# A change to a kernel

A Trainium2 kernel in raw Bass. Each change is traced through the code before it is run; then its result is given, and at the end why.

## The inputs

From the reference program:

~~~python
D_MODEL = 2048
BATCH = 1
SEQ = 256
DEPTH = 1
GRID_W = 64
CTX_LEN = 256
RWKV_HEADS = 16
RWKV_HEAD_DIM = 64
RWKV_WIDTH = RWKV_HEADS * RWKV_HEAD_DIM
DECAY_LORA = 96
ICL_LORA = 96
GATE_LORA = 64
RWKV_GN_EPS = 64e-5
GLA_HEADS = 4
GLA_KEY_DIM = 128
GLA_VAL_DIM = 256
GLA_QK_WIDTH = GLA_HEADS * GLA_KEY_DIM
GLA_V_WIDTH = GLA_HEADS * GLA_VAL_DIM
GLA_GATE_LORA = 16
GLA_TAU = 16.0
GLA_CHUNK = 64
GLA_NORM_EPS = 1e-5
D_FF_RAW = -(-8 * D_MODEL // 3)
D_FF = -(-D_FF_RAW // 256) * 256
NORM_EPS = 1e-6
RWKV_SPLITS = (RWKV_WIDTH, RWKV_WIDTH, RWKV_WIDTH, DECAY_LORA, DECAY_LORA, ICL_LORA, ICL_LORA, GATE_LORA)
GLA_SPLITS = (GLA_QK_WIDTH, GLA_QK_WIDTH, GLA_V_WIDTH, GLA_V_WIDTH, GLA_GATE_LORA, GLA_GATE_LORA)
RWKV_IN = sum(RWKV_SPLITS)
MIX_IN = RWKV_IN + sum(GLA_SPLITS)
N_IN = MIX_IN + 2 * D_MODEL
kernel_name = 'hybrid_rwkv7_gla_gated_dit_block'
~~~

The reference program's inputs, by name, type and shape:

~~~text
x: float32 [1, 256, 2048]
c: float32 [1, 2048]
ctx: float32 [1, 256, 2048]
c_ctx: float32 [2048]
ada_w: float32 [1, 2048, 12288]
ada_b: float32 [1, 12288]
norm_pre_mix: float32 [1, 2048]
norm_post_mix: float32 [1, 2048]
norm_pre_ffn: float32 [1, 2048]
norm_post_ffn: float32 [1, 2048]
w_in: float32 [1, 2048, 10720]
shift_mu: float32 [1, 3520]
rwkv_w0: float32 [1, 2, 1024]
rwkv_w2: float32 [1, 2, 96, 1024]
rwkv_a0: float32 [1, 2, 1024]
rwkv_a2: float32 [1, 2, 96, 1024]
rwkv_g2: float32 [1, 64, 1024]
rwkv_k_k: float32 [1, 1024]
rwkv_k_a: float32 [1, 1024]
rwkv_r_k: float32 [1, 16, 64]
rwkv_ln_g: float32 [1, 1024]
rwkv_ln_b: float32 [1, 1024]
w_rwkv_up: float32 [1, 1024, 2048]
gla_alpha_up: float32 [1, 2, 16, 512]
gla_alpha_b: float32 [1, 2, 512]
gla_norm_g: float32 [1, 1024]
w_gla_up: float32 [1, 1024, 2048]
w_out: float32 [1, 2048, 2048]
ffn_w_gate: float32 [1, 2048, 5632]
ffn_w_up: float32 [1, 2048, 5632]
ffn_w_down: float32 [1, 5632, 2048]
~~~

## The kernel

This version passes the check below. Parts that the changes do not touch are left out, as marked.

~~~python
import math
from contextlib import ExitStack
import concourse.bass as bass
from concourse import mybir
D = 2048
SEQ = 256
CTX = 256
GRID_W = 64
GRID_H = SEQ // GRID_W
RH, RD = 16, 64
RW = RH * RD
LORA = 96
GLORA = 64
GH, GK, GV = 4, 128, 256
GQW, GVW = GH * GK, GH * GV
GLR = 16
FF = 5632
P = 128
KT = D // P
TOK = CTX + SEQ
RWKV_IN = 3 * RW + 4 * LORA + GLORA
MIX_IN = RWKV_IN + 2 * GQW + 2 * GVW + 2 * GLR
PAIRS = RW // P
C = 64
NCH = TOK // C
# ... lines 26 to 63 left out
def hybrid_block(nc, A, out):
# ... lines 65 to 87 left out
    shared_d = dram("rwkv_kk_v_scratch", (P, 2 * PAIRS, TOK))
    r_d = dram("rwkv_r_scratch", (P, PAIRS, SEQ))
    dir_d = dram("rwkv_dir_scratch", (2, P, 3 * PAIRS, TOK))
# ... lines 91 to 226 left out
def phase_inputs(nc, A, env):
# ... lines 228 to 248 left out
        q, at = COL[name], 0
# ... lines 250 to 282 left out
    with ExitStack() as st:
        prow = alloc(st, "prow", [P, PROWS, P])
        xt = alloc(st, "xt", [P, 2, D])
# ... lines 286 to 494 left out
def phase_w_in(nc, A, env):
# ... lines 496 to 506 left out
    with ExitStack() as st:
# ... lines 508 to 532 left out
        with nc.Block() as block:
# ... lines 534 to 580 left out
            def _(pool):
# ... lines 582 to 589 left out
                pool.tensor_tensor(hx[:, KH:], b32(h_hi)[:, KH:, CTX:], b32(h_lo)[:, KH:, CTX:], ALU.add).then_inc(s_hx, 1)
            @block.vector
            def _(dve):
                def copy(seg, i, before, g, back=0):
# ... lines 594 to 598 left out
                    if seg[2]:
# ... lines 600 to 603 left out
                        dve.tensor_tensor(stage[:, g, :, CTX:], both[:, :, 0:SEQ], low[:], ALU.add).then_inc(s_evac, 1)
# ... lines 605 to 631 left out
                for n, wide in enumerate(LORA_WIDE):
# ... lines 633 to 635 left out
                    if n == LATE_FOLDS // 2:
                        dve.wait_ge(s_fold, LATE_FOLDS)
                        dve.tensor_tensor(hx[:, 0:KH], b32(h_hi)[:, 0:KH, CTX:], b32(h_lo)[:, 0:KH, CTX:], ALU.add)\
# ... lines 639 to 725 left out
class Gates:
# ... lines 727 to 736 left out
        self.first, self.tiles, self.banks = first, tiles, banks
# ... lines 738 to 747 left out
        at = MIX_IN + P * (self.first + t)
# ... lines 749 to 762 left out
    def copy(self, act, t):
# ... lines 764 to 767 left out
        act.activation(self.stage[:, s], self.banks[t % len(self.banks)][:, 0:SEQ], ACT.Copy).then_inc(self.copied, 1)
    def store(self, eng, t):
        eng.wait_ge(self.copied, t + 1)
        eng.dma_start(self.px[T_GATE + self.first + t, :, CTX:], self.stage[:, t % self.STAGES])\
# ... lines 772 to 775 left out
def phase_rwkv_pre(nc, A, out, env):
    alloc, psum, sem, col, px = (env[k] for k in ("alloc", "psum", "sem", "col", "px"))
    shared_d, r_d, dir_d, post_d = (env[k] for k in ("shared_d", "r_d", "dir_d", "post_d"))
# ... lines 779 to 795 left out
    s_lw, s_u, s_nak, s_kd, s_ks = (sem(f"r_{n}") for n in
# ... lines 797 to 802 left out
    with ExitStack() as st:
# ... lines 804 to 816 left out
        kmix = alloc(st, "kmix", [P, 2, TOK])
# ... lines 818 to 820 left out
        sh = alloc(st, "sh", [P, 3, 2, TOK])
        rr = alloc(st, "rr", [P, 3, SEQ])
        sg = alloc(st, "sg", [P, 2, 2, 2, TOK])
        dr = alloc(st, "dr", [P, 2, 2, 3, TOK])
        u = alloc(st, "u", [P, 2, 2, TOK])
        ks = alloc(st, "ks", [P, 2, SEQ])
# ... lines 827 to 833 left out
        lead, per = 32, (KT * gates.tiles - 32) // PAIRS
        def finished(j):
            return [t for t in range(gates.tiles) if lead + per * j < KT * (t + 1) <= lead + per * (j + 1)]
        with nc.Block() as block:
            @block.sync
            def _(sp):
# ... lines 840 to 845 left out
                def load(j):
# ... lines 847 to 852 left out
                          .then_inc(s_in[j % 2], 16)
                    sp.dma_start(rpad[:, j % 2, 1:SEQ + 1], px[T_R + j, :, CTX:]).then_inc(s_in[j % 2], 16)
                def store(j):
# ... lines 856 to 862 stand in the diff
                    sp.wait_ge(s_kd, 2 * (j + 1))
                    sp.wait_ge(s_lw, 2 * (j + 1))
                    for d in range(2):
                        sp.dma_start(dir_d[d].rearrange("p (a j) t -> p a j t", a=3)[:, :, j, :], dr[:, b, d])\
# ... lines 867 to 875 left out
                for j in range(PAIRS):
                    if j + 2 < PAIRS:
# ... lines 878 to 883 left out
                for b in range(2):
                    sp.wait_ge(s_st[b], 16 * N_ST * PAIRS // 2)
                for n in range(3):
                    sp.wait_ge(s_sh[n], 32 * ((PAIRS + 2 - n) // 3))
            @block.gpsimd
            def _(pool):
# ... lines 890 to 905 left out
                for j in range(PAIRS):
# ... lines 907 to 909 left out
                    for d in range(2):
                        pool.wait_ge(s_sg, 4 * j + 2 * d + 1)
                        pool.tensor_scalar(dr[:, b, d, 0, :], sg[:, b, 0, d, :], -DECAY_TOP, None, ALU.mult)\
                            .then_inc(s_lw, 1)
                        pool.wait_ge(s_sg, 4 * j + 2 * d + 2)
                        if j >= 2:
                            pool.wait_ge(s_kd, 2 * (j - 1))
                        pool.tensor_scalar(u[:, b, d, :], sg[:, b, 1, d, :], col("rwkv_k_a", j), one_minus_ka[:, j:j + 1],
                                           ALU.mult, ALU.add).then_inc(s_u, 1)
                    if j + 2 < PAIRS:
                        neighbours(j + 2)
            @block.scalar
            def _(act):
                act.wait_ge(s_lx, 80)
                for n in range(5):
                    act.activation(lmid[:, n], lpad[:, n, :, 1:SEQ + 1], ACT.Copy,
# ... lines 926 to 931 left out
                def middle(j):
# ... lines 933 to 936 left out
                    for n, m in enumerate((PAIRS + j, 2 * PAIRS + j)):
                        act.activation(mid[:, b, n], pad[:, b, n, :, 1:SEQ + 1], ACT.Copy,
                                       scale=one_minus_mu[:, m:m + 1])
                    act.activation(rmid[:, b, :], rpad[:, b, 1:SEQ + 1], ACT.Copy, scale=one_minus_mu[:, j:j + 1])\
                       .then_inc(s_mk, 1)
                def gate(j):
# ... lines 943 to 945 left out
                    act.activation(post[:, j % 2, 1, :], pgate, ACT.Copy).then_inc(s_post, 1)
                middle(0)
                middle(1)
                for j in range(PAIRS):
# ... lines 950 to 960 left out
                    for d in range(2):
                        for w, name in enumerate(("rwkv_w0", "rwkv_a0")):
                            act.wait_ge(s_z, 4 * j + 2 * d + w + 1)
                            act.activation(sg[:, b, w, d, :], pz[2 * w + d][:], ACT.Sigmoid,
                                           bias=col(name, d * PAIRS + j)).then_inc(s_sg, 1)
# ... lines 966 to 969 left out
                    if j + 2 < PAIRS:
                        middle(j + 2)
                gate(PAIRS - 1)
            @block.tensor
            def _(pe):
# ... lines 975 to 977 left out
                for j in range(PAIRS):
# ... lines 979 to 995 left out
                    pe.matmul(pbonus[:, 0:SEQ], head_ones[:], ks[:, b, :], start=True, stop=True)
                    pe.matmul(pgate[:, 0:SEQ], g2[:, at], lx[0:GLORA, 4, CTX:], start=True, stop=True).then_inc(s_bp, 1)
            @block.vector
            def _(dve):
# ... lines 1000 to 1011 left out
                def mix(j):
# ... lines 1013 to 1018 left out
                    for n, (o, m) in enumerate(((kmix[:, b, :], PAIRS + j), (sh[:, b3, 1, :], 2 * PAIRS + j))):
# ... lines 1020 to 1027 left out
                    dve.tensor_scalar(kx[:, b, :], kmix[:, b, :], col("rwkv_k_k", j), None, ALU.mult).then_inc(s_kx, 1)
                mix(0)
                for j in range(PAIRS):
                    b, b3 = j % 2, j % 3
                    if j + 1 < PAIRS:
                        mix(j + 1)
                    dve.wait_ge(s_ss, j + 1)
                    dve.tensor_scalar(nrm[:, b, :], pss[:], 1e-24, None, ALU.max).then_inc(s_mx, 1)
                    if j >= 2:
# ... lines 1037 to 1048 stand in the diff
                    dve.wait_ge(s_nrm, j + 1)
                    dve.reciprocal(nrm[:, b, :], nrm[:, b, :]).then_inc(s_inv, 1)
                    dve.wait_ge(s_inv, j + 1)
# ... lines 1052 to 1058 stand in the diff
def phase_rwkv_scan(nc, A, out, env, y_sum, yb, raw):
    alloc, psum, sem = (env[k] for k in ("alloc", "psum", "sem"))
    shared_d, r_d, dir_d, yb_d = (env[k] for k in ("shared_d", "r_d", "dir_d", "yb_d"))
    U8 = PAIRS
    GROW = 5
    names = {}
    def sm(name, d):
        if (name, d) not in names:
            names[name, d] = sem(f"s_{name}_{'fb'[d]}")
        return names[name, d]
    with ExitStack() as st:
        masks = alloc(st, "masks", [P, 2, 3 + GROW, C])
        half_eye = alloc(st, "half_eye", [P, U8, C])
        g = alloc(st, "b_gla", [P, U8, SEQ])
        eye = env["ident"]
        def pair_of(name, shape, dt=f32):
# ... lines 1075 to 1081 stand in the diff
        q12 = pair_of("q12", [U8, 2, C])
        first = pair_of("first", [U8, C])
        grown = pair_of("grown", [U8, C])
        turned = pair_of("turned", [U8, C])
        step = pair_of("step", [U8, C])
        cross = pair_of("cross", [U8, C])
        xt = pair_of("xt", [U8, C])
        t2r2 = pair_of("t2r2", [U8, 2, C])
# ... lines 1090 to 1099 stand in the diff
        refs = alloc(st, "refs", [P, 2])
        pa = [psum(st, f"pa{d}", 2 * U8 * C) for d in range(2)]
        pb = [psum(st, f"pb{d}", 2 * U8 * C) for d in range(2)]
        BANK = 512
        gates = env["gates"].begin(st, env, "s", 2 * KT - Gates.SCAN, Gates.SCAN,
                                   [pb[1][:, n * BANK:(n + 1) * BANK] for n in range(2)])
        STRICT, INCL, LOWER, LEVEL = range(4)
        HEAD = [slice(0, C), slice(C, P)]
        def flat(t):
            return t[:].rearrange("p u c -> p (u c)")
        def quads(t):
            return t.rearrange("p (b u) c -> p b u c", b=2)
        def by_parity(t):
            return t.rearrange("p (u b) c -> p b u c", b=2)
        def over_units(t):
            return t.unsqueeze(1).unsqueeze(1).broadcast_to([P, 2, U8 // 2, C])
        def mask(n, d):
            return over_units(masks[:, d, n, :])
        def narrow(p, part=0):
            at = part * (BANK // 2)
            return p[:].rearrange("p (b x) -> p b x", b=2)[:, :, at:at + BANK // 2].rearrange("p b (u c) -> p b u c", c=C)
# ... lines 1121 to 1125 left out
        def by_feature(p, j, h, part=0):
            at = (j % 2) * BANK + part * (BANK // 2) + (j // 2) * C
            return p[HEAD[h], at:at + C]
# ... lines 1129 to 1137 stand in the diff
            return (pb if l % 2 else pa)[d]
        LAST = NCH - 1
        HALVES = [(c, d) for c in range(NCH) for d in range(2)]
        def latent(c):
            return c >= CTX // C
        def first_latent(c):
            return c == CTX // C
        def adds(c):
            return c >= NCH - 2
        def at_token(c, d):
            return (c - 4) * C if d == 0 else (LAST - c) * C
        def run(step):
            def go(name, at, *which):
                if at and name in step:
                    step[name](*at, *which)
            go("prepare", HALVES[0])
            go("forward", HALVES[0])
            for n in range(len(HALVES) + 2):
# ... lines 1156 to 1161 left out
                go("grow", lev, 0)
                go("stage", lev, 1)
                go("rhs", last)
                go("prepare1", now)
                go("grow", lev, 1)
                go("stage", lev, 2)
                go("u", last)
                go("from_state", last)
                go("prepare2", now)
                go("grow", lev, 2)
                go("stage", lev, 3)
                if early:
                    go("prepare", ahead)
                    go("forward", ahead)
                go("output", last)
# ... lines 1177 to 1183 stand in the diff
                go("scores2", now)
                go("grow", lev, 4)
                go("scores3", now)
                go("close", lev)
                go("ends", now)
                go("open", now)
                go("own_part", lev)
                go("tokens", now)
                go("flips", now)
                go("inverse", lev)
                go("flips2", now)
                if not early:
                    go("prepare", ahead)
                    go("forward", ahead)
                go("halve", lev)
        with nc.Block() as block:
            @block.sync
            def _(sp):
                for c, d in HALVES:
                    at = c * C if d == 0 else (LAST + 4 - c if latent(c) else LAST - 4 - c) * C
# ... lines 1204 to 1211 stand in the diff
                        sp.dma_start(masks[:], A["scan_masks"]).then_inc(sm("masks", 0), 16)
                    if c == 2 and d == 0:
                        sp.dma_start(g[:], yb_d).then_inc(sm("gla_in", 0), 16)
# ... lines 1215 to 1228 left out
            def _(dve):
# ... lines 1230 to 1234 left out
                for h in range(2):
                    own = eye[HEAD[h], HEAD[h]]
                    dve.tensor_scalar(half_eye[HEAD[h]], own.unsqueeze(1).broadcast_to([C, U8, C]), 0.5, None, ALU.mult).then_inc(sm("init", 0), 1)
                    for t in cross + first:
                        dve.tensor_copy(t[HEAD[h]], own.unsqueeze(1).broadcast_to([C, U8, C])).then_inc(sm("init", 0), 1)
# ... lines 1240 to 1244 left out
                def prepare(c, d):
                    rev = slice(None, None, -1 if d else 1)
                    dve.wait_ge(sm("in", d), c * 16 + 16)
# ... lines 1248 to 1259 stand in the diff
                    if c:
                        dve.wait_ge(sm("rhs", d), c)
                    dve.tensor_tensor(q12[d][:, :, 0, :], kkv[d][:, 0], decays(d, 1), ALU.mult).then_inc(sm("q1", d), 1)
# ... lines 1263 to 1269 left out
                def turn(c, d, l, src):
                    dve.transpose(turned[d][:], src).then_inc(sm("turned", d), 1)
                    dve.wait_ge(sm("turned", d), c * GROW + (l + 1))
                    dve.tensor_tensor(quads(step[d][:]), quads(turned[d][:]), mask(LEVEL + l, 1 - d), ALU.mult)\
                       .then_inc(sm("step", d), 1)
                def stage(c, d, l):
                    dve.wait_ge(sm("step", d), c * GROW + l)
                    dve.wait_ge(sm("level", d), c * GROW + l)
                    turn(c, d, l, narrow(level(d, l - 1)))
                def scores1(c, d):
# ... lines 1280 to 1284 left out
                    dve.copy_predicated(first[d][:], masks[:, 1 - d, LOWER, :].unsqueeze(1).broadcast_to([P, U8, C])
                                        .bitcast(mybir.dt.uint32), paired(pb[d])[:, :, 0, :])\
                       .then_inc(sm("first", d), 1)
                def scores2(c, d):
                    n = 2 if latent(c) else 1
                    dve.wait_ge(sm("t2r2", d), c + 1)
                    dve.tensor_tensor(t2r2[d][:, :, 0:n, :], paired(pa[d])[:, :, 0:n, :],
                                      masks[:, d, STRICT:STRICT + n, :].unsqueeze(1).broadcast_to([P, U8, n, C]), ALU.mult)\
                       .then_inc(sm("t2", d), 1)
                def scores3(c, d):
                    if latent(c):
                        dve.wait_ge(sm("n", d), c + 1)
                        dve.tensor_tensor(r1[d][:], paired(pb[d])[:, :, 1, :],
                                          masks[:, d, INCL, :].unsqueeze(1).broadcast_to([P, U8, C]), ALU.mult)\
                           .then_inc(sm("r1", d), 1)
# ... lines 1300 to 1313 left out
                def halve(c, d):
                    dve.wait_ge(sm("k", d), c + 1)
                    dve.scalar_tensor_tensor(out=quads(xt[d][:]), in0=narrow(pa[d]), scalar=0.5,
                                             in1=quads(half_eye[:]), op0=ALU.mult, op1=ALU.add)\
                       .then_inc(sm("inverse", d), 1)
                def state(c, d):
                    if c == LAST:
                        return
                    dve.wait_ge(sm("st", d), c + 1)
                    dve.tensor_tensor(by_parity(S[d][:]), by_parity(S[d][:]), narrow(pa[d], 1), ALU.add).then_inc(sm("sadd", d), 1)
                    dve.wait_ge(sm("sadd", d), c + 1)
                    dve.wait_ge(sm("e_end", d), c + 1)
                    dve.tensor_tensor(S[d][:], S[d][:], e_end[d][:].unsqueeze(2).broadcast_to([P, U8, C]), ALU.mult)\
                       .then_inc(sm("S", d), 1)
                def output(c, d):
# ... lines 1329 to 1333 left out
                    dve.tensor_tensor(by_parity(yat), by_parity(yat), narrow(pb[d]), ALU.add).then_inc(sm("ysum", d), 1)
                run(dict(prepare=prepare, prepare1=prepare1, prepare2=prepare2, prepare3=prepare3, stage=stage, scores1=scores1, scores2=scores2, scores3=scores3,
                         close=close, open=open_, halve=halve, state=state, output=output))
            @block.scalar
            def _(act):
                act.wait_ge(sm("init", 0), 16)
                def prepare(c, d):
                    act.wait_ge(sm("b", d), c + 1)
                    if c:
                        act.wait_ge(sm("s12", d), c)
                    act.activation(es[d][:], b[d][:], ACT.Exp, bias=refs[:, 1:2], scale=-1.0).then_inc(sm("es", d), 1)
# ... lines 1345 to 1351 left out
                def ends(c, d):
# ... lines 1353 to 1355 left out
                    act.activation(e_end[d][:].unsqueeze(2), b[d][:, :, last:last + 1], ACT.Exp).then_inc(sm("e_end", d), 1)
                    if (c, d) == (0, 0):
                        gates.copy(act, 0)
                def output(c, d):
                    if not latent(c) or adds(c):
                        return
                    act.wait_ge(sm("y", d), c - 3)
                    yat = y_sum[:, :, at_token(c, d):at_token(c, d) + C]
# ... lines 1364 to 1376 stand in the diff
                    if (c, d, l) == (0, 0, 4):
                        gates.copy(act, 1)
                def close(c, d):
                    act.wait_ge(sm("level", d), c * GROW + GROW)
                    act.activation(quads(grown[d][:]), narrow(level(d, GROW - 1)), ACT.Copy).then_inc(sm("grown", d), 1)
                def rhs_copy(c, d):
                    act.wait_ge(sm("rhs", d), c + 1)
# ... lines 1384 to 1390 stand in the diff
            def _(pool):
                for t in S:
                    pool.memset(t[:], 0.0).then_inc(sm("cleared", 0), 1)
# ... lines 1394 to 1399 left out
            def _(pe):
# ... lines 1401 to 1403 left out
                FOURS = [[(j, 0), (j + 1, 1), (j, 1), (j + 1, 0)] for j in range(0, U8, 2)]
                UNITS = [unit for four in FOURS for unit in four]
                def feat(t, j, h):
                    return t[HEAD[h], j, :]
                def tok(t, j, h):
# ... lines 1409 to 1414 stand in the diff
                    return tok if l % 2 else odd_last
                def scores1(c, d):
                    if (c, d) == (0, 1):
                        pe.wait_ge(gates.copied, Gates.SCAN)
                    pe.wait_ge(sm("q1", d), c + 1)
                    pe.wait_ge(sm("s12", d), c + 1)
# ... lines 1421 to 1425 left out
                        else:
                            pe.wait_ge(sm("ycopy", d), c - 4)
                    n = 2 if latent(c) else 1
# ... lines 1429 to 1435 stand in the diff
                    n = 2 if latent(c) else 1
# ... lines 1437 to 1449 stand in the diff
                    pe.wait_ge(sm("first", d), c + 1)
                    if latent(c):
                        pe.wait_ge(sm("r1", d), c - 3)
# ... lines 1453 to 1462 stand in the diff
                    pe.wait_ge(sm("step", d), c * GROW + (l + 1))
                    if l:
                        pe.wait_ge(sm("grown", d), c * GROW + l)
                    if l == 0:
                        pe.wait_ge(sm("s1t", d), c + 1)
                    if l == 1:
                        pe.wait_ge(sm("s2t", d), c + 1)
                    src, of = (grown, held(l - 1)) if l else (first, tok)
                    for j, h in UNITS:
# ... lines 1472 to 1474 left out
                def inverse(c, d):
# ... lines 1476 to 1478 left out
                    for j, h in UNITS:
                        last = pe.matmul(placed(GROW)(pa[d], j, h), of(cross[d], j, h), of(grown[d], j, h),
                                         start=True, stop=True)
# ... lines 1482 to 1490 stand in the diff
                        pe.wait_ge(sm("S", d), c)
                    pe.wait_ge(sm("own", d), c + 1)
                    for j, h in UNITS:
                        last = pe.matmul(by_token(pb[d], j, h), feat(q12[d][:, :, 0, :], j, h), feat(S[d], j, h), start=False, stop=True, skip_group_check=True)
                    last.then_inc(sm("rhs", d), 1)
                def u_step(c, d):
# ... lines 1497 to 1503 stand in the diff
                        return
                    pe.wait_ge(sm("rhsc", d), c + 1)
                    for j, h in UNITS:
                        last = pe.matmul(by_feature(pb[d], j, h), feat(S[d], j, h), feat(q12[d][:, :, 1, :], j, h), start=j < 2, stop=False, skip_group_check=True)
                    last.then_inc(sm("from_state", d), 1)
                def output(c, d):
                    if not latent(c):
                        return
                    pe.wait_ge(sm("r1", d), c - 3)
# ... lines 1513 to 1548 stand in the diff
    ident, ones, yb_d = (env[k] for k in ("ident", "ones", "yb_d"))
    BT = SEQ // P
    LEVELS = 8
# ... lines 1552 to 1568 left out
    with ExitStack() as st:
# ... lines 1570 to 1579 left out
        vt = alloc(st, "g_vt", [P, 2 * BT, GVW])
# ... lines 1581 to 1584 left out
        kc = alloc(st, "kc", [P, GH, CTX])
        kct = alloc(st, "kct", [P, GH, BT, P])
        S = [alloc(st, f"g_S{d}", [P, GH, GV]) for d in range(2)]
# ... lines 1588 to 1593 left out
        one = alloc(st, "one", [P, 1])
# ... lines 1595 to 1601 left out
        with nc.Block() as block:
            @block.sync
            def _(sp):
# ... lines 1605 to 1614 left out
                sp.dma_start(qr[:], rows(T_GQ, GH, CTX)).then_inc(s_q, 16)
                sp.dma_start(gm[:], A["gla_masks"]).then_inc(s_mask, 16)
                sp.dma_start(gr[:], rows(T_GG, VT, CTX)).then_inc(s_g, 16)
# ... lines 1618 to 1632 left out
            def _(pool):
                pool.wait_ge(s_k, 16)
                pool.tensor_copy(k[:].rearrange("p f (c r) -> p f c r", r=GRID_H), colmajor(kr[:, :, CTX:])).then_inc(s_kp, 1)
                pool.wait_ge(s_v, 16)
                pool.tensor_copy(vp[:].rearrange("p f (c r) -> p f c r", r=GRID_H), colmajor(vr[:, :, CTX:])).then_inc(s_vp, 1)
# ... lines 1638 to 1643 left out
            def _(act):
                for n in range(2 * GH):
# ... lines 1646 to 1648 left out
                    act.activation(zb[d][:, h, 0:CTX], pl[n % 4][:, 0:CTX], ACT.Identity, bias=bias)
                    act.activation(zb[d][:, h, CTX:].rearrange("p (c r) -> p c r", r=GRID_H),
                                   pl[n % 4][:, CTX:].rearrange("p (r c) -> p c r", c=GRID_W), ACT.Identity,
# ... lines 1652 to 1665 left out
                for f in range(GH):
                    act.activation(q[:, f].rearrange("p (c r) -> p c r", r=GRID_H),
                                   qr[:, f].rearrange("p (r c) -> p c r", c=GRID_W), ACT.Copy, scale=float(GK) ** -0.5)
                    act.activation(q_twice[:, f].rearrange("p (c r) -> p c r", r=GRID_H),
                                   qr[:, f].rearrange("p (r c) -> p c r", c=GRID_W), ACT.Copy,
                                   scale=2 * float(GK) ** -0.5).then_inc(s_qp, 1)
                for n in range(2 * VT * BT // 4):
                    act.wait_ge(s_vt, n + 1)
                    blk, f = n // 2, 4 * (n % 2)
                    act.activation(vt[:, blk, f * P:(f + 4) * P], pl[n % 4][:], ACT.Copy).then_inc(s_vtc, 1)
                for d in range(2):
                    act.wait_ge(s_be, d + 1)
                    act.activation(kc[:], kc[:], ACT.Exp, scale=1 / GLA_TAU).then_inc(s_bx, 1)
                    act.activation(qb[d][:], B[d][:, :, CTX:], ACT.Exp, scale=1 / GLA_TAU).then_inc(s_qb, 1)
                    for n in range(2):
                        act.wait_ge(s_kt, 2 * d + n + 1)
                        act.activation(kct[:, 2 * n:2 * n + 2].rearrange("p f b s -> p (f b s)"), pl[n][:], ACT.Copy)\
                           .then_inc(s_ktc, 1)
                    for n in range(2):
                        act.wait_ge(s_S, 2 * d + n + 1)
                        act.activation(S[d][:, 2 * n:2 * n + 2, :].rearrange("p f v -> p (f v)"), pl[2 + n][:], ACT.Copy)\
# ... lines 1687 to 1689 left out
                for n, (l, d) in enumerate(ORDER):
# ... lines 1691 to 1695 left out
                    if l == LEVELS - 1:
                        act.wait_ge(s_att, n + 1)
                        src, dst = (0, 1) if d == 0 else (1, 0)
                        act.activation(att[:, :, src, dst, :], pl[2 * (n % 2)][:].rearrange("p (h t) -> p h t", h=GH),
                                       ACT.Copy).then_inc(s_sel2, 1)
                gates.copy(act, 12)
                gates.copy(act, 13)
                for n in range(VT // 2):
                    act.wait_ge(s_o, n + 1)
                    act.activation(o[:, 2 * n:2 * n + 2, :], po[n][:].rearrange("p (f t) -> p f t", f=2), ACT.Copy)\
# ... lines 1706 to 1715 left out
            def _(dve):
# ... lines 1717 to 1722 left out
                dve.tensor_reduce(fold[:], ident[:].rearrange("p (b j) -> p j b", j=32).unsqueeze(1)
                                  .broadcast_to([P, 4, 32, 4]), mybir.AxisListType.X, ALU.add).then_inc(s_fold, 1)
# ... lines 1725 to 1732 left out
                for d in range(2):
# ... lines 1734 to 1739 left out
                    rev = slice(None, None, -1 if d else 1)
                    dve.tensor_tensor_scan(out=B[d][:].rearrange("p h t -> p (h t)")[:, rev],
                                           data0=keep[:].rearrange("p h t -> p (h t)"),
                                           data1=zb[d][:].rearrange("p h t -> p (h t)")[:, rev], initial=0.0,
                                           op0=ALU.mult, op1=ALU.add).then_inc(s_b, 1)
                for d in range(2):
                    end = 0 if d else CTX - 1
# ... lines 1747 to 1749 left out
                    dve.tensor_tensor(kc[:], B[d][:, :, end:end + 1].broadcast_to([P, GH, CTX]), B[d][:, :, 0:CTX],
# ... lines 1751 to 1753 left out
                    dve.tensor_tensor(kc[:], kc[:], kr[:, :, 0:CTX], ALU.mult).then_inc(s_kc, 1)
# ... lines 1755 to 1757 left out
                def diff(n):
# ... lines 1759 to 1763 left out
                    x = B[d][:, :, CTX:].rearrange("p h (n two m) -> p h n two m", two=2, m=m)
# ... lines 1765 to 1915 left out
def phase_mix(nc, A, out, env, y, ya, yb, m, h2, hid, slots, raw, place):
# ... lines 1917 to 1950 left out
    row = place("o_gain_row", 64, [P, D])
# ... lines 1952 to 1956 left out
    half = place("f_low", 126, [P, 2, 2, SEQ])
# ... lines 1958 to 1977 left out
    with ExitStack() as st:
# ... lines 1979 to 1994 left out
        with nc.Block() as block:
            @block.sync
            def _(sp):
# ... lines 1998 to 2015 left out
                for t in range(2 * NT, 2 * NT + KT):
# ... lines 2017 to 2020 left out
                    if k == 6:
# ... lines 2022 to 2024 left out
                        sp.dma_start(row[:], row_d[0:1, :].broadcast_to([P, D])).then_inc(s_row, 16)
# ... lines 2026 to 2034 left out
                for t in range(RAW, ND):
                    dring.load(sp, wd[:, t:t + 1, :], t, t, (1, TILE))
                    if t == RAW + 2:
                        sp.wait_ge(fring.used, T_UP)
                        sp.dma_start(drow[:], row_d[1:2, :].broadcast_to([P, D])).then_inc(s_drow, 16)
# ... lines 2040 to 2044 left out
            def _(act):
                def low_half(t):
# ... lines 2047 to 2049 left out
                    act.activation(low[:], two_banks(pp[t % 2], 1), ACT.Copy).then_inc(s_low, 1)
# ... lines 2051 to 2058 left out
                def ya_hi(c):
                    act.wait_ge(s_y, c + 1)
                    act.activation(two(ya[:, 0], c), two(y, c), ACT.Copy).then_inc(s_yahi, 1)
                def m_hi(n):
                    act.wait_ge(s_m, n + 1)
                    act.activation(m[:, 0, 2 * n:2 * n + 2, :], work[:, n % 2], ACT.Copy).then_inc(s_hi, 1)
# ... lines 2065 to 2127 left out
                for p in range(KT // 2):
                    act.wait_ge(s_hb, 2 * p + 2)
                    act.activation(h2[:, 0, 2 * p:2 * p + 2, :], hb[:, p % 2], ACT.Copy).then_inc(s_hhi, 1)
# ... lines 2131 to 2135 left out
                def hid_hi(n, at):
                    act.wait_ge(s_fb, n + 1)
                    act.activation(hid[:, 0, bass.ds(at, 2), :], stage[:], ACT.Copy).then_inc(s_fhi, 1)
# ... lines 2139 to 2177 left out
            def _(dve):
# ... lines 2179 to 2301 left out
                def sums(n, g):
# ... lines 2303 to 2306 left out
                    for b in range(2):
                        dve.tensor_copy(half[:, b], two_banks(pf[g][b], 1)).then_inc(s_flow, 1)
                    dve.wait_ge(s_flow, n * 2 + 1)
                    dve.tensor_tensor(stage[:], two_banks(pf[g][0], 0), half[:, 0], ALU.add).then_inc(s_gate, 1)
                    dve.wait_ge(s_flow, n * 2 + 2)
                    dve.tensor_tensor(up[:], two_banks(pf[g][1], 0), half[:, 1], ALU.add).then_inc(s_up, 1)
# ... lines 2313 to 2568 left out
~~~

## The check

Each version is built for the chip and then run in the instruction-level simulator with its race detector on. The run must end, and the outputs must be finite and agree with the reference within bounds. A version can fail by a data race, a semaphore race, a deadlock, NaN or inf, wrong values, a read of memory that it has not written, or a refusal by the build. The simulator fills memory that was never written with NaN and refuses most reads of bytes that still belong to an earlier tile.

## Change 1, to the kernel above

~~~diff
--- before.py
+++ after.py
@@ -856,7 +856,8 @@
                     b = j % 2
                     sp.wait_ge(s_kk, j + 1)
                     sp.wait_ge(s_mix, 3 * (j + 1))
-                    sp.dma_start(shared_d.rearrange("p (a j) t -> p a j t", a=2)[:, :, j, :], sh[:, j % 3])\
+                    beside = PAIRS + 1 - 2 * b
+                    sp.dma_start(shared_d[:, j:j + beside + 1:beside, :], sh[:, j % 3])\
                       .then_inc(s_sh[j % 3], 16)
                     sp.dma_start(r_d[:, j, :], rr[:, j % 3, :]).then_inc(s_sh[j % 3], 16)
                     sp.wait_ge(s_nak, 2 * (j + 1))
@@ -1037,12 +1038,12 @@
                         dve.wait_ge(s_st[b], 16 * N_ST * (j // 2))
                     for d in range(2):
                         dve.wait_ge(s_u, 2 * j + d + 1)
-                        dve.tensor_tensor(dr[:, b, d, 2, :], u[:, b, d, :], kmix[:, b, :], ALU.mult).then_inc(s_kd, 1)
+                        dve.tensor_tensor(dr[:, b, d, 2 - b, :], u[:, b, d, :], kmix[:, b, :], ALU.mult).then_inc(s_kd, 1)
                     dve.wait_ge(s_kd, 2 * (j + 1))
                     dve.wait_ge(s_mix, 3 * (j + 1))
                     if j >= 2:
                         dve.wait_ge(s_bp, j - 1)
-                    dve.tensor_tensor(ks[:, b, :], dr[:, b, 0, 2, CTX:], dr[:, b, 1, 2, CTX:], ALU.add).then_inc(s_ks, 1)
+                    dve.tensor_tensor(ks[:, b, :], dr[:, b, 0, 2 - b, CTX:], dr[:, b, 1, 2 - b, CTX:], ALU.add).then_inc(s_ks, 1)
                     dve.wait_ge(s_ks, j + 1)
                     dve.scalar_tensor_tensor(out=ks[:, b, :], in0=ks[:, b, :], scalar=col("rwkv_r_k", j),
                                              in1=rr[:, b3, :], op0=ALU.mult, op1=ALU.mult).then_inc(s_rk, 1)
@@ -1052,7 +1053,7 @@
                     dve.tensor_tensor(sh[:, b3, 0, :], kx[:, b, :], nrm[:, b, :], ALU.mult).then_inc(s_kk, 1)
                     dve.wait_ge(s_kk, j + 1)
                     for d in range(2):
-                        dve.scalar_tensor_tensor(out=dr[:, b, d, 1, :], in0=sg[:, b, 1, d, :], scalar=-1.0,
+                        dve.scalar_tensor_tensor(out=dr[:, b, d, 1 + b, :], in0=sg[:, b, 1, d, :], scalar=-1.0,
                                                  in1=sh[:, b3, 0, :], op0=ALU.mult, op1=ALU.mult).then_inc(s_nak, 1)
                     dve.wait_ge(s_bp, j + 1)
                     dve.tensor_tensor(post[:, b, 0, :], pbonus[:, 0:SEQ], sh[:, b3, 1, CTX:], ALU.mult).then_inc(s_post, 1)
@@ -1075,7 +1076,8 @@
             return [alloc(st, f"{name}_{x}", [P] + shape, dt) for x in "fb"]
         kkv = pair_of("kkv", [2, U8, C])
         rc = pair_of("rc", [U8, C])
-        ldr = pair_of("ldr", [3, U8, C])
+        ld = pair_of("ld", [U8, C])
+        s12 = pair_of("s12", [U8, 2, C])
         b = pair_of("b", [U8, C])
         e2 = pair_of("e2", [U8, C + 1])
         es = pair_of("es", [U8, C])
@@ -1090,10 +1092,8 @@
         t2, r2 = [[t[:, :, n, :] for t in t2r2] for n in range(2)]
         r1 = pair_of("r1", [U8, C])
         rhs = pair_of("rhs", [U8, C])
-        vt = pair_of("vt", [U8, C])
-        s1t = pair_of("s1t", [U8, C])
-        s2t = pair_of("s2t", [U8, C])
-        u = pair_of("u", [U8, C])
+        uv = pair_of("uv", [2, U8, C])
+        s12t = pair_of("s12t", [2 * U8, C])
         S = pair_of("S", [U8, C])
         e_end = pair_of("e_end", [U8])
         keep = alloc(st, "keep", [P, U8 * C])
@@ -1129,9 +1129,12 @@
         def by_token(p, j, h, part=0):
             at = h * BANK + part * (BANK // 2) + (j // 2) * C
             return p[HEAD[j % 2], at:at + C]
-        def by_token_pair(p, j, h, n):
+        def by_token_pair(p, j, h, n, half):
             at = h * BANK + (j // 2) * 2 * C
-            return p[HEAD[j % 2], at:at + n * C]
+            return p[HEAD[half], at:at + n * C]
+        def in_flips(p, j, h):
+            at = (j // 4) * BANK + (j // 2 % 2) * P + h * C
+            return p[HEAD[j % 2], at:at + C]
         def placed(l):
             return by_token if l % 2 else by_feature
         def level(d, l):
@@ -1177,7 +1180,6 @@
                 go("output2", last)
                 go("prepare3", now)
                 go("state", last)
-                go("state2", last)
                 go("grow", lev, 3)
                 go("stage", lev, 4)
                 go("scores1", now)
@@ -1204,8 +1206,10 @@
                     if c:
                         for n in ("q1", "b", "s2tr"):
                             sp.wait_ge(sm(n, d), c)
-                    sp.dma_start(ldr[d][:].rearrange("p a u t -> p (a u) t"), dir_d[d, :, :, at:at + C])\
-                      .then_inc(sm("in", d), 16)
+                    sp.dma_start(ld[d][:], dir_d[d, :, 0:U8, at:at + C]).then_inc(sm("in", d), 16)
+                    for x in range(2):
+                        sp.dma_start(s12[d][:, :, x, :], dir_d[d, :, U8 * (x + 1):U8 * (x + 2), at:at + C])\
+                          .then_inc(sm("in_s", d), 16)
                     sp.dma_start(kkv[d][:].rearrange("p a u t -> p (a u) t"), shared_d[:, :, at:at + C])\
                       .then_inc(sm("in_kkv", d), 16)
                     if c == 0 and d == 0:
@@ -1248,12 +1252,13 @@
                     if c:
                         dve.wait_ge(sm("e_end", d), c)
                     dve.tensor_tensor_scan(out=flat(b[d])[:, rev], data0=keep[:],
-                                           data1=ldr[d][:, 0].rearrange("p u c -> p (u c)")[:, rev], initial=0.0,
+                                           data1=flat(ld[d])[:, rev], initial=0.0,
                                            op0=ALU.mult, op1=ALU.add).then_inc(sm("b", d), 1)
                 def prepare1(c, d):
                     dve.wait_ge(sm("es", d), c + 1)
-                    dve.tensor_tensor(ldr[d][:, 1:3], ldr[d][:, 1:3], es[d][:].unsqueeze(1).broadcast_to([P, 2, U8, C]),
-                                      ALU.mult).then_inc(sm("s12", d), 1)
+                    dve.wait_ge(sm("in_s", d), c * 32 + 32)
+                    dve.tensor_tensor(s12[d][:], s12[d][:], es[d][:].unsqueeze(2).broadcast_to([P, U8, 2, C]), ALU.mult)\
+                       .then_inc(sm("s12", d), 1)
                 def prepare2(c, d):
                     dve.wait_ge(sm("in_kkv", d), c * 16 + 16)
                     dve.wait_ge(sm("e2", d), c + 1)
@@ -1364,13 +1369,14 @@
                     act.activation(by_parity(yat), narrow(pb[d]), ACT.Copy).then_inc(sm("ycopy", d), 1)
                 def tokens(c, d):
                     act.wait_ge(sm("vtr", d), c + 1)
-                    act.activation(quads(vt[d][:]), narrow(pb[d]), ACT.Copy).then_inc(sm("vt", d), 1)
+                    for x in range(2):
+                        act.activation(quads(uv[d][HEAD[x], 1 - x]), narrow(pb[d])[HEAD[x]], ACT.Copy).then_inc(sm("vt", d), 1)
                 def flips(c, d):
                     act.wait_ge(sm("s1tr", d), c + 1)
-                    act.activation(quads(s1t[d][:]), narrow(pa[d]), ACT.Copy).then_inc(sm("s1t", d), 1)
+                    act.activation(quads(s12t[d][:, 0:U8]), narrow(pa[d]), ACT.Copy).then_inc(sm("s1t", d), 1)
                 def flips2(c, d):
                     act.wait_ge(sm("s2tr", d), c + 1)
-                    act.activation(quads(s2t[d][:]), narrow(pb[d]), ACT.Copy).then_inc(sm("s2t", d), 1)
+                    act.activation(quads(s12t[d][:, U8:]), narrow(pb[d]), ACT.Copy).then_inc(sm("s2t", d), 1)
                 def stage(c, d, l):
                     act.wait_ge(sm("turned", d), c * GROW + (l + 1))
                     act.activation(quads(grown[d][:]), narrow(level(d, l - 1)), ACT.Copy).then_inc(sm("grown", d), 1)
@@ -1384,7 +1390,8 @@
                     act.activation(quads(rhs[d][:]), narrow(pb[d]), ACT.Copy).then_inc(sm("rhsc", d), 1)
                 def u_step(c, d):
                     act.wait_ge(sm("u", d), c + 1)
-                    act.activation(quads(u[d][:]), narrow(pa[d]), ACT.Copy).then_inc(sm("uc", d), 1)
+                    for x in range(2):
+                        act.activation(quads(uv[d][HEAD[x], x]), narrow(pa[d])[HEAD[x]], ACT.Copy).then_inc(sm("uc", d), 1)
                 run(dict(prepare=prepare, forward=forward, ends=ends, output=output,
                          tokens=tokens, flips=flips, flips2=flips2, stage=stage, close=close, rhs=rhs_copy, u=u_step))
             @block.gpsimd
@@ -1409,6 +1416,16 @@
                     return t[HEAD[j % 2], U8 // 2 * h + j // 2, :]
                 def flip(t, j, h):
                     return t[HEAD[j % 2], j // 2 * 2 + h, :]
+                def v_of(d, j, h):
+                    return uv[d][HEAD[1 - j % 2], j % 2, j // 2 * 2 + h, :]
+                def u_of(d, j, h):
+                    return uv[d][HEAD[j % 2], j % 2, j // 2 * 2 + h, :]
+                def across(t, j, h):
+                    return t[HEAD[1 - j % 2], U8 // 2 * h + j // 2, :]
+                def s1_of(d, j, h):
+                    return s12[d][HEAD[h], j, j % 2, :]
+                def s2_of(d, j, h):
+                    return s12[d][HEAD[h], j, 1 - j % 2, :]
                 def odd_last(t, j, h):
                     return t[HEAD[h], U8 // 2 * (j % 2) + j // 2, :]
                 def held(l):
@@ -1429,7 +1446,7 @@
                     if latent(c):
                         pe.wait_ge(sm("q2", d), c - 3)
                     for j, h in UNITS:
-                        last = pe.matmul(by_token_pair(pb[d], j, h, n), feat(ldr[d][:, 1], j, h),
+                        last = pe.matmul(by_token_pair(pb[d], j, h, n, j % 2), s1_of(d, j, h),
                                          q12[d][HEAD[h], j, 0:n, :].rearrange("p q c -> p (q c)"), start=True, stop=True)
                     last.then_inc(sm("n", d), 1)
                 def scores2(c, d):
@@ -1437,13 +1454,18 @@
                     if c:
                         pe.wait_ge(sm("sadd", d), c)
                     for j, h in UNITS:
-                        last = pe.matmul(by_token_pair(pa[d], j, h, n), feat(ldr[d][:, 2], j, h),
+                        last = pe.matmul(by_token_pair(pa[d], j, h, n, 1 - j % 2), s2_of(d, j, h),
                                          q12[d][HEAD[h], j, 0:n, :].rearrange("p q c -> p (q c)"), start=True, stop=True)
                     last.then_inc(sm("t2r2", d), 1)
                 def turn_all(p, t, d):
                     for j in range(0, U8, 2):
                         at = (j // 4) * BANK + (j // 2 % 2) * P
                         last = pe.transpose(p[d][:, at:at + P], t[:, j:j + 2, :].rearrange("p u c -> p (u c)"), eye[:])
+                    return last
+                def turn_factors(p, pairs, d):
+                    for j in pairs:
+                        at = (j // 2 % 2) * BANK + (j % 2) * P
+                        last = pe.transpose(p[d][:, at:at + P], s12[d][:, j].rearrange("p x c -> p (x c)"), eye[:])
                     return last
                 def tokens(c, d):
                     pe.wait_ge(sm("in_kkv", d), c * 16 + 16)
@@ -1453,10 +1475,10 @@
                     turn_all(pb, kkv[d][:, 1], d).then_inc(sm("vtr", d), 1)
                 def flips(c, d):
                     pe.wait_ge(sm("t2", d), c + 1)
-                    turn_all(pa, ldr[d][:, 1], d).then_inc(sm("s1tr", d), 1)
+                    turn_factors(pa, range(U8 // 2), d).then_inc(sm("s1tr", d), 1)
                 def flips2(c, d):
-                    pe.wait_ge(sm("vt", d), c + 1)
-                    turn_all(pb, ldr[d][:, 2], d).then_inc(sm("s2tr", d), 1)
+                    pe.wait_ge(sm("vt", d), c * 2 + 2)
+                    turn_factors(pb, range(U8 // 2, U8), d).then_inc(sm("s2tr", d), 1)
                 def grow(c, d, l):
                     if (c, d) == (0, 0) and l < 4:
                         gates.multiply(pe, KT + 4 * l, 4)
@@ -1482,9 +1504,9 @@
                     last.then_inc(sm("k", d), 1)
                 def own_part(c, d):
                     pe.wait_ge(sm("t2", d), c + 1)
-                    pe.wait_ge(sm("vt", d), c + 1)
+                    pe.wait_ge(sm("vt", d), c * 2 + 2)
                     for j, h in UNITS:
-                        last = pe.matmul(by_token(pb[d], j, h), tok(t2[d], j, h), flip(vt[d], j, h), start=j < 2, stop=False, skip_group_check=True)
+                        last = pe.matmul(by_token(pb[d], j, h), across(t2[d], j, h), v_of(d, j, h), start=j < 2, stop=False, skip_group_check=True)
                     last.then_inc(sm("own", d), 1)
                 def rhs_sum(c, d):
                     if c:
@@ -1497,7 +1519,7 @@
                     pe.wait_ge(sm("inverse", d), c + 1)
                     pe.wait_ge(sm("rhsc", d), c + 1)
                     for j, h in UNITS:
-                        last = pe.matmul(by_token(pa[d], j, h), tok(xt[d], j, h), tok(rhs[d], j, h), start=True, stop=True)
+                        last = pe.matmul(in_flips(pa[d], j, h), tok(xt[d], j, h), tok(rhs[d], j, h), start=True, stop=True)
                     last.then_inc(sm("u", d), 1)
                 def from_state(c, d):
                     if not latent(c):
@@ -1513,36 +1535,31 @@
                     pe.wait_ge(sm("t2", d), c + 1)
                     pe.wait_ge(sm("from_state", d), c - 3)
                     for j, h in UNITS:
-                        pe.matmul(by_feature(pb[d], j, h), flip(vt[d], j, h), tok(r2[d], j, h), start=False, stop=False, skip_group_check=True)
+                        last = pe.matmul(by_feature(pb[d], j, h), v_of(d, j, h), across(r2[d], j, h), start=False, stop=False,
+                                         skip_group_check=True)
+                    last.then_inc(sm("y_own", d), 1)
                 def output2(c, d):
                     if not latent(c):
                         return
-                    pe.wait_ge(sm("uc", d), c + 1)
+                    pe.wait_ge(sm("uc", d), c * 2 + 2)
+                    pe.wait_ge(sm("y_own", d), c - 3)
                     for j, h in UNITS:
-                        last = pe.matmul(by_feature(pb[d], j, h), tok(u[d], j, h), tok(r1[d], j, h), start=False, stop=True, skip_group_check=True)
+                        last = pe.matmul(by_feature(pb[d], j, h), u_of(d, j, h), tok(r1[d], j, h), start=False, stop=True, skip_group_check=True)
                     last.then_inc(sm("y", d), 1)
                 def state(c, d):
                     if c == LAST:
                         return
-                    pe.wait_ge(sm("uc", d), c + 1)
+                    pe.wait_ge(sm("uc", d), c * 2 + 2)
+                    pe.wait_ge(sm("s1t", d), c + 1)
                     pe.wait_ge(sm("s2t", d), c + 1)
-                    for j, h in UNITS:
-                        last = pe.matmul(by_feature(pa[d], j, h, 1), flip(s2t[d], j, h), flip(vt[d], j, h), start=j < 2,
-                                         stop=False, skip_group_check=True)
-                    last.then_inc(sm("st_own", d), 1)
-                def state2(c, d):
-                    if c == LAST:
-                        return
-                    pe.wait_ge(sm("uc", d), c + 1)
-                    pe.wait_ge(sm("s1t", d), c + 1)
-                    pe.wait_ge(sm("st_own", d), c + 1)
-                    for j, h in UNITS:
-                        last = pe.matmul(by_feature(pa[d], j, h, 1), flip(s1t[d], j, h), tok(u[d], j, h), start=False, stop=True,
-                                         skip_group_check=True)
+                    for j in range(U8):
+                        for h in range(2):
+                            last = pe.matmul(by_feature(pa[d], j, h, 1), s12t[d][:, 2 * j + h, :], uv[d][:, j % 2, j // 2 * 2 + h, :],
+                                             start=True, stop=True)
                     last.then_inc(sm("st", d), 1)
                 run(dict(scores1=scores1, scores2=scores2, tokens=tokens, flips=flips, flips2=flips2,
                          grow=grow, inverse=inverse, own_part=own_part, rhs=rhs_sum, u=u_step,
-                         from_state=from_state, state=state, state2=state2, output=output, output2=output2))
+                         from_state=from_state, state=state, output=output, output2=output2))
 GLA_COPY = {4: 6, 8: 8, 13: 10}
 def phase_gla(nc, A, out, env):
     alloc, psum, sem, col, px = (env[k] for k in ("alloc", "psum", "sem", "col", "px"))
~~~

### Trace

1. The hunks in order.
 - Pre store: the second row written to `shared_d` moves from 8+j to j+`beside`.
 - Pre DVE: kd goes to `dr` slot 2-b, `ks` reads slot 2-b, nak goes to slot 1+b.
 - Scan buffers: `ldr` becomes `ld` and `s12`; `vt`, `u` become `uv`; `s1t`, `s2t` become `s12t`.
 - Helpers: `by_token_pair` gains `half`, and `in_flips` is new. `state2` leaves the schedule.
 - SP: three loads per chunk replace one for `dir_d`, with new semaphore `in_s`.
 - DVE: the scan reads `ld`; `prepare1` waits `in_s` and scales `s12`.
 - ACT: the `tokens` and `u_step` copies are split by partition half (two increments each); the flips go to `s12t`.
 - PE: new operand helpers, `turn_factors`, doubled `vt`/`uc` counts, `in_flips` in `u_step`, semaphore `y_own`, and one K=128 `state` in place of two K=64 passes.

2. Does the stepped store stay in bounds and disjoint? For j=0, `beside`=9 and the slice 0:10:9 gives rows 0, 9. For j=1, `beside`=7 gives 1, 8. For j=6 the slice 6:16:9 gives 6, 15; for j=7, 7:15:7 gives 7, 14. Even j fill 9, 11, 13, 15 and odd j fill 8, 10, 12, 14. All 16 rows are written once, kk stays in order, and v is swapped within each couple of pairs. The source `sh[:, j % 3]` is [P,2,TOK], matching two rows.

3. `dr` slots: b=0 gives nak 1, kd 2; b=1 gives nak 2, kd 1. They never coincide, slot 0 remains Pool's log decay, and `ks` reads 2-b after `s_kd` reaches 2(j+1). The SP still waits for `s_nak` and `s_kd` at 2(j+1), and the DVE still waits `s_st[b]` before rewriting. In DRAM, row 8+j is nak for even j and kd for odd j.

4. Loads: `s12[:, :, x, :]` takes rows 8(x+1) to 8(x+2), so `s12[:, j, x]` is nak when x = j%2. `s1_of` picks x=j%2 and `s2_of` picks 1-j%2, which agrees. Could one of the two DMAs be counted early on the shared `in_s`? The wait is c*32+32: 32, 64, ... 256 at c=7. Both full increments are needed to reach it, and chunk c+1 is issued only after `s2tr` reaches c+1, which follows this wait. No early completion can fill the count.

5. WAR on `s12`: its readers are `scores1`, `scores2`, `flips` (pairs 0..3) and `flips2` (pairs 4..7, increments `s2tr`). All are on PE, and the Trainium skill's tensor engine page says matmuls complete in program order, so the last one covers the rest. `ld` is read by the scan only, covered by `b`. The broadcast of `es` to [P,8,2,64] matches `s12`. ACT's next `es` write waits for `s12`.

6. Does v land where `v_of` reads? `turn_all` on `kkv[:,1]` puts slot j (even j) on partitions 0-63; by step 2 this is v of pair j+1. ACT x=0 copies partitions 0-63 to `uv[.., 1]`, x=1 copies 64-127 to `uv[.., 0]`. `v_of` for j=0 reads HEAD[1], index 0; for j=1, HEAD[0], index 1. Column (j//4)*512+(j//2%2)*128+h*64 read through `narrow` is unit j//2*2+h, as used. Agreement.

7. u: `in_flips` uses the same columns, partitions HEAD[j%2]; ACT writes HEAD[x] to index x; `u_of` reads HEAD[j%2], index j%2. For j=7, h=1: column 512+128+64=704, ending at 768, inside `narrow`'s first half-bank. So `uv[:, 0]` holds u on 0-63 and v on 64-127, and `uv[:, 1]` the reverse. Every half of all eight units is written before a K=128 read.

8. `turn_factors`: for j=0..3 the columns are 0, 128, 512, 640, giving `s12t` units 0..7 as 2j+h. For j=4..7 the same columns in `pb` give units 8..15, again 2j+h. Partitions are x*64+token: even j has s1 low, s2 high; odd j has s2 low, s1 high. Against `uv`, both parities form s1·u + s2·v. The output HEAD[h] at bank j%2, part 1, unit j//2 is what `by_parity(S)` adds. The sum is unchanged.

9. Is `start=True` on each state matmul harmful? The PSUM page says it clears bits over the bank and written quadrants, not data. Each state output is complete in one matmul, and u in part 0 has been copied because PE waits `uc` at 2c+2. No printed pending group lies in `pa`; the output group is in `pb`. It holds.

10. `scores2` now writes HEAD[1-j%2], so t2 and r2 sit on the opposite half. `across` reads HEAD[1-j%2] at unit 4h+j//2, which is what the paired copy leaves, and that is v's half, so both operands share partitions. `first` and r1 keep half j%2, paired with `tok` and `u_of`. The STRICT and INCL masks are applied to both halves in the passing code, where even and odd pairs each need the proper triangle, so the swap meets equal masks.

11. Row tiles. The PSUM page warns that two row tiles writing one bank × quadrant together collide.
 - `scores2`: bank h, always row tile h.
 - `own_part`: quadrants of j%2 from row tile 1-j%2 only; `rhs_sum` may use another row tile but waits `own`.
 - `output` after `from_state`: waits `from_state`.
 - `output2` now uses row tile j%2 against `output`'s 1-j%2 in the same bank × quadrant. This is the new danger. `pe.wait_ge(sm("y_own", d), c - 3)` closes it: 1 at c=4, 4 at c=7, one increment per latent chunk.
 - `u_step`: adjacent (0,0), (1,1) share bank 0 with different row tiles but different quadrants. The vendor text quoted there forbids a shared bank, while the measured collision is per bank × quadrant. Old `own_part` had (1,1) then (0,1) in bank 1 from different row tiles on different quadrants, the same kind of access. It stays a small residual risk.
 - `state` spans all rows, after `uc`; the following `scores2` waits `sadd`.

12. Counts: `vt` and `uc` now rise by 2 per chunk. The waits in `flips2`, `own_part`, `output2` and `state` are c*2+2. v being present in `state` follows from `own_part`'s earlier wait on the same queue. No printed wait keeps the old count; some scan lines are left out. ACT's rewrites of `uv` and `s12t` for the next chunk wait on `vtr`, `u`, `s1tr`, `s2tr`, all later on PE than `state` of the previous chunk of that direction.

13. Deadlock: `state` waits `s1t` and `s2t` of its own chunk, which `grow` 0 and 1 already required. `st_own` disappears with both its sides; `st` is still incremented once. `y_own` is produced by an earlier PE instruction. No cycle appears.

14. Space and legality: `ld`+`s12` is 24 units as `ldr` was, `uv` 16 as `vt`+`u`, `s12t` 16 as before, so growth is zero. Two semaphores per direction are added and one removed, net +2 in all; the total cannot be formed. ACT copies start at partition 0 or 64 on both sides and write SBUF. K=128 with M=64 at column 64 is a legal tile.

15. Weighing: the layouts agree from DRAM to the state sum, and every changed count matches. The riskiest new access is `output2` accumulating behind `output` from another row tile, closed by the `y_own` wait. What remains is `u_step`'s shared bank and unseen waits. A pass is forecast.

Verdict before the run: it passes the check (chance of passing: 87 in 100).

### Result

The version passed the check.

## Why change 1 passed

A near version failed with a data race:

~~~text
PsumBankConflict: PSUM bank conflict (core 0): PE WRITE(pb0) and the earlier PE WRITE(pb0) both use PSUM bank 4, partitions 0-31, and nothing orders them: the earlier instruction is PE instruction #5172 and engine PE is only synchronized with PE instructions through #5143. PSUM collision: two Tensor Engine matmuls from different row tiles (stationary operands at SBUF partitions 64 and 0, tiling mode 64x64) write the same PSUM bank quadrant (partitions 0-63 and 0-63) without ordering. The PE array runs different row tiles of one tiling mode concurrently; on trn2 this is NRT error 1004 (PSUM_COLLISION) at 4 or more fp32 columns per matmul and silently wrong sums at 1-2 columns.
[cut]
~~~

From that version to this one:

~~~diff
--- before.py
+++ after.py
@@ -1536,9 +1536,12 @@
                     pe.wait_ge(sm("from_state", d), c - 3)
                     for j, h in UNITS:
-                        pe.matmul(by_feature(pb[d], j, h), v_of(d, j, h), across(r2[d], j, h), start=False, stop=False, skip_group_check=True)
+                        last = pe.matmul(by_feature(pb[d], j, h), v_of(d, j, h), across(r2[d], j, h), start=False, stop=False,
+                                         skip_group_check=True)
+                    last.then_inc(sm("y_own", d), 1)
                 def output2(c, d):
                     if not latent(c):
                         return
                     pe.wait_ge(sm("uc", d), c * 2 + 2)
+                    pe.wait_ge(sm("y_own", d), c - 3)
                     for j, h in UNITS:
                         last = pe.matmul(by_feature(pb[d], j, h), u_of(d, j, h), tok(r1[d], j, h), start=False, stop=True, skip_group_check=True)
~~~

The change moves v to the partition half opposite to u. `output` now loads `v_of`, which is `HEAD[1 - j % 2]`, and `output2` loads `u_of`, which is `HEAD[j % 2]`. Both write `by_feature(pb[d], j, h)`: bank `j % 2` of `pb`, partitions `HEAD[h]`. Two row tiles thus accumulate into the same bank and quadrants.

The PSUM page and the message give the rule: TensorE writes from different row tiles of one tiling mode into one bank × quadrant need ordering, and issue order on the queue is not enough.

This version orders them. `output` ends with `last.then_inc(sm("y_own", d), 1)`, and `output2` waits `pe.wait_ge(sm("y_own", d), c - 3)`: 1 at c=4, 4 at c=7.

The near version differs only in lacking that pair. Its message names two PE writes of `pb0`, bank 4, partitions 0-63, with stationary operands at partitions 64 and 0. That fits even j and h=0: `v_of` at 64, then `u_of` at 0. The message names the instructions only by number, but adding this increment and this wait alone removed the race, so the fault lies between `output` and `output2`.

Before the change `flip(vt[d], j, h)` and `tok(u[d], j, h)` both lay in `HEAD[j % 2]`, one row tile, so no wait was needed.

The trace in hindsight. The forecast was right. Step 11 decided it: it named `output2` behind `output` as the new danger and the `y_own` wait as what closes it, with correct counts 1 and 4. Step 5 is false where it lists four readers of `s12` and says "All are on PE": `prepare1` on DVE also reads `s12` in place. The conclusion stands, because `scores1` waits `sm("s12", d)`. Step 12's order of `state` before the next chunk's copies rests partly on left-out lines of `run`, and step 10's equal masks on mask contents not printed; the pass supports both. The pass also settles, for the checker only, the `u_step` doubt over different quadrants of one bank. On a chip that is not run here; the PSUM page has a general vendor caution about row tiles sharing a bank and a collision measured per bank × quadrant.

To carry over. When an operand of an accumulating matmul moves to another partition half, recompute the row tile of every matmul writing that PSUM bank × quadrant, and look for a completion wait between any two of one tiling mode whose row tiles now differ.
